# A change to a kernel

A Trainium2 kernel in Tile for eight cores. Each change is traced through the code before it is run; then its result is given, and at the end why.

## The inputs

From the reference program:

~~~python
D_MODEL = 1024
BATCH = 1
SEQ = 512
DEPTH = 1
HEAD_DIM = 64
MIX_WIDTH = D_MODEL
RWKV_WIDTH = MIX_WIDTH // 2
FOX_WIDTH = MIX_WIDTH - RWKV_WIDTH
RWKV_HEADS = RWKV_WIDTH // HEAD_DIM
FOX_HEADS = FOX_WIDTH // HEAD_DIM
DECAY_LORA = 64
AAA_LORA = 64
GATE_LORA = 128
RWKV_IN = 3 * RWKV_WIDTH + DECAY_LORA + AAA_LORA + GATE_LORA
FOX_IN = 3 * FOX_WIDTH + FOX_HEADS
IN_WIDTH = RWKV_IN + FOX_IN
RWKV_SPLITS = [RWKV_WIDTH, 2 * RWKV_WIDTH, 3 * RWKV_WIDTH,
               3 * RWKV_WIDTH + DECAY_LORA, 3 * RWKV_WIDTH + DECAY_LORA + AAA_LORA]
FOX_SPLITS = [FOX_WIDTH, 2 * FOX_WIDTH, 3 * FOX_WIDTH]
Q_BLOCK = 128
N_EXPERTS = 32
TOP_K = 4
D_FF = D_MODEL
MOE_BLOCK = 128
SWIGLU_ALPHA = 1.702
SWIGLU_LIMIT = 7.0
RMS_EPS = 1e-5
RWKV_GN_EPS = 64e-5
kernel_name = "hymba_rwkv7_fox_moe_layer"
~~~

The reference program's inputs, by name, type and shape, before any split over the cores:

~~~text
x: bfloat16 [1, 512, 1024]
attn_norm_g: bfloat16 [1, 1024]
w_in: bfloat16 [1, 1024, 3336]
rwkv_mu: bfloat16 [1, 1792]
rwkv_w0: bfloat16 [1, 512]
rwkv_w_up: bfloat16 [1, 64, 512]
rwkv_a0: bfloat16 [1, 512]
rwkv_a_up: bfloat16 [1, 64, 512]
rwkv_g_up: bfloat16 [1, 128, 512]
rwkv_k_k: bfloat16 [1, 512]
rwkv_k_a: bfloat16 [1, 512]
rwkv_r_k: bfloat16 [1, 8, 64]
rwkv_ln_w: bfloat16 [1, 512]
rwkv_ln_b: bfloat16 [1, 512]
fox_f_bias: bfloat16 [1, 8]
fox_out_g: bfloat16 [1, 512]
w_out: bfloat16 [1, 1024, 1024]
ffn_norm_g: bfloat16 [1, 1024]
router_w: bfloat16 [1, 1024, 32]
router_b: bfloat16 [1, 32]
expert_w1: bfloat16 [1, 32, 1024, 2048]
expert_b1: bfloat16 [1, 32, 2048]
expert_w2: bfloat16 [1, 32, 1024, 1024]
expert_b2: bfloat16 [1, 32, 1024]
final_norm_g: bfloat16 [1024]
~~~

## The kernel

This version passes the check below. Parts that the changes do not touch are left out, as marked.

~~~python
import numpy as np
from concourse import bass, mybir
F32 = mybir.dt.float32
F16 = mybir.dt.float16
BF = mybir.dt.bfloat16
I32 = mybir.dt.int32
AF = mybir.ActivationFunctionType
OP = mybir.AluOpType
AX = mybir.AxisListType
GROUPS = [list(range(8))]
CAP = 96
SCALE_LN = 2.0 ** 30
DEC = float(np.exp(-0.5))
def input_shard_spec():
    m = ("core_a", "core_b", "hbm")
    return {
        "rwkv_w0": (None, m),
        "rwkv_w_up": (None, None, m),
        "rwkv_a0": (None, m),
        "rwkv_a_up": (None, None, m),
        "rwkv_g_up": (None, None, m),
        "rwkv_k_k": (None, m),
# ... lines 23 to 32 left out
def kernel(tc, ins, outs):
    nc = tc.nc
    V, A, G, PE, SP = nc.vector, nc.scalar, nc.gpsimd, nc.tensor, nc.sync
    out = outs[0]
    LO, HI = slice(0, 64), slice(64, 128)
    const = tc.alloc_tile_pool(name="const", bufs=1)
    wp = tc.alloc_tile_pool(name="wp", bufs=8)
    psum = tc.alloc_tile_pool(name="ps", bufs=7, space=bass.MemoryType.PSUM)
    def bank(shape, dt=F32, name="bk"):
        return psum.tile(shape, dt, tag="b", name=name)
    wbank = psum.tile([128, 512], F32, tag="warm", bufs=1, name="wbank")
    def warm(lhsT, rhs, n=1):
        sz = rhs.free_size() if hasattr(rhs, "free_size") else rhs.shape[-1]
        m = lhsT.shape[-1]
        for _ in range(n):
            i = PE.matmul(wbank[0:m, 0:sz], lhsT, rhs, start=True, stop=True)
        return i
    def wslot(shape, dt=BF, name="ws"):
        return wp.tile(shape, dt, tag="w", name=name)
    def ct(shape, dt, name):
        return const.tile(shape, dt, name=name)
    def act(o, i, f, **kw):
        return A.activation(o, i, f, **kw)
# ... lines 56 to 63 left out
    NR = 16
# ... lines 65 to 71 left out
    FX = 1792
# ... lines 73 to 75 left out
    A.dma_start(out=agr[:], in_=ins["attn_norm_g"][0:1, :].rearrange("o (k c) -> (o k) c", c=128))
    SP.dma_start(out=w_sb[:, :, 256:512], in_=wsrc[:, :, 1536:1792])
    mu = ins["rwkv_mu"]
    A.dma_start(out=prow[3:5, :], in_=mu[0:1, 1536:1792].rearrange("o (g c) -> (o g) c", c=128))
# ... lines 80 to 82 left out
    SP.dma_start(out=pr3[0:3, 0, :], in_=mu3[:, bass.ds(pid * 64, 64)])
    SP.dma_start(out=pr3[0:3, 1, :], in_=mu3[:, bass.ds(pid * 64, 64)])
    for dst, base in ((128, 512), (0, 0), (576, 1024), (512, FX), (640, FX + 512), (768, FX + 1024)):
        SP.dma_start(out=w_sb[:, :, dst:dst + 64], in_=wsrc[:, :, bass.ds(pid * 64 + base, 64)])
    with nc.allow_non_contiguous_dma(reason="one gate column"):
        SP.dma_start(out=w_sb[:, :, 832:833], in_=wsrc[:, :, bass.ds(pid + (FX + 1536), 1)])
# ... lines 89 to 111 left out
    eps_rms = ct([128, 1], F32, "eps_rms")
# ... lines 113 to 117 left out
    for _ in range(22):
# ... lines 119 to 124 left out
    pool_a = tc.alloc_tile_pool(name="pa", bufs=1)
    def f32t(name):
        return pool_a.tile([128, 512], F32, tag="F", bufs=11, name=name)
    def h16t(name, dt=F16):
        return pool_a.tile([128, 512], dt, tag="H", bufs=15, name=name)
    def half(name, dt=F16):
        return pool_a.tile([128, 256], dt, tag="Q", bufs=10, name=name)
# ... lines 132 to 136 left out
    for b in range(4):
        lr = pool_a.tile([128, 1], F32, tag="lr", bufs=4, name="lr")
# ... lines 139 to 166 left out
    msk = pool_a.tile([128, 4, 128], BF, name="msk")
# ... lines 168 to 208 left out
    def proj(c):
        p = bank([128, 512], F32, f"pu{c}")
        for k in range(8):
            last_mm[0] = PE.matmul(p[:], w_sb[:, k, c * 128:(c + 1) * 128], hT[:, k, :], start=k == 0, stop=k == 7)
        return p
    def shift(p, mc, name, hs=slice(0, 128)):
        u = f32t(name)
        act(u[hs, :], p[hs, :], AF.Identity, scale=omu[hs, mc:mc + 1])
        V.scalar_tensor_tensor(u[hs, 1:512], p[hs, 0:511], pc[hs, mc:mc + 1], u[hs, 1:512], op0=OP.mult, op1=OP.add)
        return u
    def recip1p(e, o, hs=slice(0, 128)):
        V.tensor_scalar(e[hs, :], e[hs, :], 1.0, 2.0 ** 62, op0=OP.add, op1=OP.min)
        act(e[hs, :], e[hs, :], AF.Ln)
        act(o[hs, :], e[hs, :], AF.Exp, scale=-1.0)
# ... lines 223 to 265 left out
    WC = pool_a.tile([128, 4], F32, name="WC")
# ... lines 267 to 269 left out
    AR = pool_a.tile([128, 4, 2, 128], F32, name="AR")
# ... lines 271 to 273 left out
    KB = f32t("KB")
# ... lines 275 to 277 left out
    KE = f32t("KE")
    V.tensor_mul(KE[:], KB[:], E2[:])
    u_v = shift(p_vq, 2, "u_v", HI)
    qT = pool_a.tile([128, 512], F16, name="qT")
    kT = pool_a.tile([128, 512], F16, name="kT")
# ... lines 283 to 291 left out
    fl = pool_a.tile([128, 4], F32, name="fl")
    V.tensor_scalar(fl[:], pvt[:, :, 64], fb[:], None, op0=OP.add)
    fa = pool_a.tile([128, 4], F32, name="fa")
    act(fa[:], fl[:], AF.Abs)
    act(fa[:], fa[:], AF.Exp, scale=-1.0)
    act(fa[:], fa[:], AF.Ln, bias=1.0)
    lf = pool_a.tile([128, 4], F32, name="lf")
    V.scalar_tensor_tensor(lf[:], fl[:], 0.0, fa[:], op0=OP.min, op1=OP.subtract)
    fv = pool_a.tile([128, 4, 64], F16, name="fv")
    act(fv[:], pvt[:, :, 0:64], AF.Copy)
    p_fk = proj(5)
    act(kT[LO, :], p_fk[LO, :], AF.Copy)
    p_gl = proj(3)
    ptt = bank([1, 4], F32, "ptt")
    PE.matmul(ptt[:], ones32[:, 0:1], lf[:], start=True, stop=True)
    tsc = pool_a.tile([1, 4], F32, name="tsc")
    V.tensor_tensor_scan(tsc[:], ones32[0:1, 0:4], ptt[:], 0.0, op0=OP.mult, op1=OP.add)
    V.tensor_add(lf[0:1, 1:4], lf[0:1, 1:4], tsc[0:1, 0:3])
    for _ in range(3):
        wi = warm(w_sb[:, 0, 384:512], hT[:, 0, :], 1)
        tc.add_manual_dep(wi.ins, last_mm[0].ins.name, mybir.DependencyInfo(mybir.DependencyClass.NoSync, mybir.DependencyReason.DATA) if hasattr(mybir.DependencyClass, "NoSync") else mybir.DependencyInfo(mybir.DependencyClass.Sync, mybir.DependencyReason.DATA), reason="after the projections")
    kbe = h16t("kbe")
    V.tensor_mul(kbe.rearrange("p (c t) -> p c t", c=4), KE.rearrange("p (c t) -> p c t", c=4), WC[:].unsqueeze(2).to_broadcast([128, 4, 128]))
    va = h16t("va")
    act(va[LO, :].rearrange("p (c t) -> p c t", c=4), AR[LO, :, 0, :], AF.Copy)
    act(va[HI, :], u_v[HI, :], AF.Copy)
    rho16 = h16t("rho16")
    G.tensor_copy(rho16[LO, :].rearrange("p (c t) -> p c t", c=4), AR[LO, :, 1, :])
    NT = h16t("NT")
    N_ = h16t("N_")
    EnT = h16t("EnT")
    BT = h16t("BT")
    DT = h16t("DT")
    def as3(t):
        return t.rearrange("p (c t) -> p c t", c=4)
# ... lines 327 to 330 left out
    paes = []
    for hv in range(2):
        pae = bank([128, 2, 2, 128], F32, "pae")
        for j in range(2):
            c = 2 * hv + j
            PE.matmul(pae[:, j].rearrange("p a t -> p (a t)"), KE[HI, c * 128:(c + 1) * 128], AR[HI, c, :, :].rearrange("p a t -> p (a t)"), start=True, stop=True)
        paes.append(pae)
    bd_ev = [None, None]
    def nt_half(hv):
        V.tensor_mul(as3(NT)[:, 2 * hv:2 * hv + 2, :], paes[hv][:, :, 0, :], mAE[:, 0, :].unsqueeze(1).to_broadcast([128, 2, 128]))
    def en_half(hv):
        V.tensor_mul(as3(EnT)[:, 2 * hv:2 * hv + 2, :], paes[hv][:, :, 1, :], mAE[:, 1, :].unsqueeze(1).to_broadcast([128, 2, 128]))
    def bc4(m, n=4):
        return m[:].unsqueeze(1).to_broadcast([128, n, 128])
    tok = pool_a.tile([128, 4, 256], F16, name="tok")
    def tokens(hv):
        pt = bank([128, 2, 256], F32, "pt")
        for j in range(2):
            c = 2 * hv + j
            PE.matmul(pt[:, j, 0:128], va[:, c * 128:(c + 1) * 128], cmat[:], start=True, stop=True)
            PE.matmul(pt[:, j, 128:256], kbe[:, c * 128:(c + 1) * 128], sgn[:], start=True, stop=True)
        return lambda: act(tok[:, 2 * hv:2 * hv + 2, :], pt[:], AF.Copy)
    XB = h16t("XB")
    def pairs_bd(hv):
        pbd = bank([128, 2, 2, 128], F32, "pbd")
        for j in range(2):
            c = 2 * hv + j
            PE.matmul(pbd[:, j].rearrange("p a t -> p (a t)"), KE[LO, c * 128:(c + 1) * 128], AR[LO, c, :, :].rearrange("p a t -> p (a t)"), start=True, stop=True)
        def ev():
            V.tensor_mul(as3(BT)[:, 2 * hv:2 * hv + 2, :], pbd[:, :, 0, :], mBD[:, 0, :].unsqueeze(1).to_broadcast([128, 2, 128]))
            V.tensor_mul(as3(DT)[:, 2 * hv:2 * hv + 2, :], pbd[:, :, 1, :], mBD[:, 1, :].unsqueeze(1).to_broadcast([128, 2, 128]))
        return ev
    def make_xb():
        pBV = bank([128, 4, 64], F32, "pBV")
        for c in range(4):
            PE.matmul(pBV[:, c, :], BT[:, c * 128:(c + 1) * 128], tok[:, c, 64:128], start=True, stop=True)
        def ev():
            V.tensor_copy(as3(XB)[:, :, 64:128], pBV[:])
            G.tensor_copy(as3(XB)[:, :, 0:64], tok[:, :, 0:64])
        return ev
    mix = ct([128, 512], F16, "mix")
    lsum = pool_a.tile([128, 4], F32, name="lsum")
    oss = pool_a.tile([128, 4], F32, name="oss")
    osb = pool_a.tile([128, 4, 64], F32, name="osb")
    Pfs = {}
    def fox_score(j):
        n = 128 * (j + 1)
        pS = bank([128, 512], F32, "pS")
        if j:
            PE.matmul(pS[:, 0:n - 128], qT[:, j * 128:(j + 1) * 128], kT[:, 0:n - 128], start=True, stop=True)
        PE.matmul(pS[:, n - 128:n], qT[:, j * 128:(j + 1) * 128], kT[:, n - 128:n], start=True, stop=False)
        PE.matmul(pS[:, n - 128:n], identb[:], cneg[:], start=False, stop=True)
        def ev():
            nm = pool_a.tile([128, 1], F32, tag="nm", bufs=2, name="nm")
            V.tensor_reduce(nm[:], pS[:, 0:n], axis=AX.X, op=OP.max, negate=True)
            Pf = h16t("Pf")
            act(Pf[:, 0:n], pS[:, 0:n], AF.Exp, bias=nm[:], accum_out=lsum[:, j:j + 1])
            Pfs[j] = Pf
        return ev
    PTs = {}
    def fox_tr(j):
        n = 128 * (j + 1)
        Pf = Pfs[j]
        pPT = bank([128, 512], F16, "pPT")
        for i in range(j + 1):
            PE.transpose(pPT[:, i * 128:(i + 1) * 128], Pf[:, i * 128:(i + 1) * 128], ident16[:])
        def ev():
            PT = h16t("PT")
            V.tensor_copy(PT[:, 0:n], pPT[:, 0:n])
            PTs[j] = PT
        return ev
    def fox_out(j):
        PT = PTs[j]
        po = bank([128, 64], F32, "po")
        for i in range(j + 1):
            PE.matmul(po[:], PT[:, i * 128:(i + 1) * 128], fv[:, i, :], start=i == 0, stop=i == j)
        def ev():
            oj = pool_a.tile([128, 64], BF, tag="oj", bufs=2, name="oj")
            act(oj[:], po[:], AF.Square, accum_out=oss[:, j:j + 1])
            act(osb[:, j, :], po[:], AF.Copy)
        return ev
    def fox_end():
        l2 = pool_a.tile([128, 4], F32, name="l2")
        V.scalar_tensor_tensor(l2[:], lsum[:], 64e-5, lsum[:], op0=OP.mult, op1=OP.mult)
        V.tensor_add(l2[:], l2[:], oss[:])
        act(l2[:], l2[:], AF.Ln, scale=1.0 / 64.0)
        act(l2[:], l2[:], AF.Exp, scale=-0.5)
        o16 = pool_a.tile([128, 4, 64], F16, name="o16")
        V.tensor_mul(o16[:], osb[:], l2[:].unsqueeze(2).to_broadcast([128, 4, 64]))
        st["o16"] = o16
    def fox_end2():
        o16 = st["o16"]
        pOT = bank([64, 512], F16, "pOT")
        for j in range(4):
            PE.transpose(pOT[:, j * 128:(j + 1) * 128], o16[:, j, :], ident16[:])
        V.tensor_scalar(mix[LO, :], pOT[:], pc[LO, 12:13], None, op0=OP.mult)
    st = {}
    def gate1():
        st["ug"] = u_g = shift(p_gl, 4, "u_g")
    def gate1b():
        u_g = st["ug"]
        eg = f32t("eg")
        act(eg[:], u_g[:], AF.Exp, scale=-1.0)
        sg = h16t("sg")
        recip1p(eg, sg)
        st["sg"] = sg
        rkk = h16t("rkk", F16)
        V.scalar_tensor_tensor(rkk[LO, :], u_r[LO, :], pc[LO, 9:10], KB[LO, :], op0=OP.mult, op1=OP.mult)
        st["rkk"] = rkk
    def gate2():
        pg = bank([128, 512], F32, "pg")
        PE.matmul(pg[:], gup[:], st["sg"][:], start=True, stop=True)
        pb = bank([128, 512], F32, "pb")
        PE.matmul(pb[:], ones16[LO, :], st["rkk"][LO, :], start=True, stop=True)
        def ev():
            g1 = f32t("g1")
            g2 = f32t("g2")
            V.tensor_mul(g2[HI, :], u_v[HI, :], pb[HI, :])
            act(g1[HI, :], pg[HI, :], AF.Copy, scale=pc[HI, 10:11])
            V.scalar_tensor_tensor(g2[HI, :], g2[HI, :], pc[HI, 11:12], pg[HI, :], op0=OP.add, op1=OP.mult)
            st["g1"], st["g2"] = g1, g2
        return ev
    gate1()
    for hv in range(2):
        bd_ev[hv] = pairs_bd(hv)
    def hs(h):
        return slice(256 * h, 256 * h + 256)
    def as2(t):
        return t.rearrange("p (c t) -> p c t", c=2)
    nto = {}
    for z in (2, 4, 8, 16, 32, 64):
        nto[z] = pool_a.tile([128, 512], F16, name=f"nto{z}")
    def mk_nto(z, E):
        E.tensor_mul(as3(nto[z]), as3(NT), bc4(off[z]))
# ... lines 465 to 484 left out
    fill = {
        2: [lambda: tokens(0), lambda: tokens(1)],
        4: [lambda: bd_ev[0], lambda: fox_score(0), lambda: fox_score(1)],
        8: [lambda: bd_ev[1], lambda: fox_tr(0), lambda: fox_score(2)],
        16: [lambda: make_xb(), lambda: fox_tr(1), lambda: fox_out(0), lambda: fox_score(3)],
        32: [lambda: fox_tr(2), lambda: fox_out(1), gate2],
        64: [lambda: fox_tr(3), lambda: fox_out(2)],
    }
    for z in (2, 4, 8, 16, 32, 64):
        Xs = []
        for h in range(2):
# ... lines 496 to 498 left out
            X = half("X")
            if h == 0:
                act(X[:], pX[:], AF.Copy)
            else:
                V.tensor_copy(X[:], pX[:])
            Xs.append(X)
        evs = [f() for f in fill[z]]
        for h in range(2):
            X = Xs[h]
            if z < 64:
                pT = bank([128, 256], F32, "pT")
                for j in range(2):
                    cj = slice(j * 128, (j + 1) * 128)
                    PE.matmul(pT[:, cj], ident16[:], Ts[h][:, cj], start=True, stop=False)
                    PE.matmul(pT[:, cj], TTs[h][:, cj], X[:, cj], start=False, stop=True)
                Tn = half("Tn")
                act(Tn[:], pT[:], AF.Copy)
                Ts[h] = Tn
            pTT = bank([128, 256], F32, "pTT")
            for j in range(2):
                cj = slice(j * 128, (j + 1) * 128)
                PE.matmul(pTT[:, cj], X[:, cj], TTs[h][:, cj], start=True, stop=True)
            TTn = half("TTn") if z < 64 else TTfin[:, hs(h)]
            V.tensor_add(TTn[:] if z < 64 else TTn, pTT[:], TTs[h][:])
            TTs[h] = TTn
        for f in evs:
            f()
        if z == 2:
            act(kT[64:65, :], pcum[:], AF.Copy, scale=-1.0)
            V.scalar_tensor_tensor(kT[96:97, :], pcum[:], -1.0, kT[64:65, :], op0=OP.mult, op1=OP.subtract)
    TT = TTfin
    pP = bank([128, 512], F32, "pP")
    Pm = h16t("Pm")
    for h in range(2):
        for j in range(2):
            c = 2 * h + j
            cs = slice(c * 128, (c + 1) * 128)
            PE.matmul(pP[:, cs], TT[:, cs], XB[:, cs], start=True, stop=True)
    act(Pm[:, hs(0)], pP[:, hs(0)], AF.Copy)
    V.tensor_copy(Pm[:, hs(1)], pP[:, hs(1)])
    dW = pool_a.tile([64, 2, 64], F32, name="dW")
    for j in range(2):
        G.tensor_scalar(dW[:, j, :], ident32[LO, LO], WC[LO, j + 1:j + 2], None, op0=OP.mult)
    pG = bank([64, 2, 64], F32, "pG")
    Ms = pool_a.tile([64, 3, 64], F16, name="Ms")
    GT = pool_a.tile([64, 2, 64], F16, name="GT")
    pM = {}
    def m_part(c):
        pM[c] = bank([64, 64], F32, "pM")
        PE.matmul(pM[c][:], tok[:, c, 128:192], tok[:, c, 64:128], start=True, stop=False)
        PE.matmul(pM[c][:], tok[:, c, 192:256], Pm[:, c * 128 + 64:(c + 1) * 128], start=False, stop=c == 0)
    zer = pool_a.tile([128, 64], F16, name="zer")
    V.memset(zer[:], 0.0)
    chain = [None]
    def mm(o, l, r, start, stop):
        i = PE.matmul(o, l, r, start=start, stop=stop)
        if chain[0] is not None:
            tc.add_manual_dep(i.ins, chain[0].ins.name, mybir.DependencyInfo(mybir.DependencyClass.NoSync, mybir.DependencyReason.DATA), reason="order")
        chain[0] = i
    def m_two(c):
        pM[c] = bank([64, 64], F32, "pM")
        mm(pM[c][:], tok[:, c, 128:192], tok[:, c, 64:128], True, False)
        mm(pM[c][:], tok[:, c, 192:256], Pm[:, c * 128 + 64:(c + 1) * 128], False, c == 0)
    pY = bank([128, 512], F32, "pY")
    pRY = bank([128, 512], F32, "pRY")
    def ry(c):
        mm(pRY[:, c * 128:(c + 1) * 128], Pm[:, c * 128:(c + 1) * 128], EnT[:, c * 128:(c + 1) * 128], True, True)
    def de(c):
        cs = slice(c * 128, (c + 1) * 128)
        mm(pY[HI, cs], tok[:, c, 64:128], DT[:, cs], False, False)
        mm(pY[HI, cs], Pm[:, c * 128 + 64:(c + 1) * 128], EnT[:, cs], False, False)
    Rm = h16t("Rm")
    m_two(0)
    act(Ms[:, 0, :], pM[0][:], AF.Copy)
    for j in range(2):
        mm(pG[:, j, :], Pm[:, (j + 1) * 128:(j + 1) * 128 + 64], tok[:, j + 1, 192:256], True, True)
        V.tensor_add(GT[:, j, :], pG[:, j, :], dW[:, j, :]) if False else None
    V.tensor_add(GT[:], pG[:], dW[:])
    m_two(1)
    for c in range(4):
        ry(c)
    mm(pM[1][:], GT[:, 0, :], Ms[:, 0, :], False, True)
    act(Ms[:, 1, :], pM[1][:], AF.Copy)
    for h in (hs(0), hs(1)):
        V.tensor_add(Rm[LO, h], pRY[LO, h], rho16[LO, h])
    m_two(2)
    mm(pY[HI, :], zer[:], EnT[:], True, False)
    mm(pM[2][:], GT[:, 1, :], Ms[:, 1, :], False, True)
    act(Ms[:, 2, :], pM[2][:], AF.Copy)
    for c in range(4):
        de(c)
    for c in range(1, 4):
        mm(pY[HI, c * 128:(c + 1) * 128], Ms[:, c - 1, :], Rm[LO, c * 128:(c + 1) * 128], False, c == 3)
    ysq = h16t("ysq", BF)
    G.memset(ysq[LO, :], 0.0)
    pvar = bank([128, 512], F32, "pvar")
    rs = f32t("rs")
    g1, g2 = st["g1"], st["g2"]
    for c in (1, 3):
        if c % 2 == 1:
            h = hs(c // 2)
            act(ysq[HI, h], pY[HI, h], AF.Square)
            V.tensor_mul(g1[HI, h], g1[HI, h], pY[HI, h])
    fox_out(3)()
    fox_end()
    for h in (hs(0), hs(1)):
        PE.matmul(pvar[:, h], o64b[HI, :], ysq[HI, h], start=True, stop=True)
    fox_end2()
    for h in (hs(0), hs(1)):
        act(rs[HI, h], pvar[HI, h], AF.Ln, bias=eps_gn[HI, :])
    for h in (hs(0), hs(1)):
        act(rs[HI, h], rs[HI, h], AF.Exp, scale=-0.5)
        V.tensor_mul(rs[HI, h], rs[HI, h], g1[HI, h])
        V.tensor_add(mix[HI, h], rs[HI, h], g2[HI, h])
    warm(ident16[:], ysq[:], 6)
    pool_a.release()
    wo_sb = wslot([128, 8, 1024], BF, "wo_sb")
    dmas = []
    gdep = []
    def wdma(o, i):
        d = SP.dma_start(out=o, in_=i)
        if len(dmas) >= 4:
            tc.add_manual_dep(d.ins, dmas[-4].ins.name, mybir.DependencyInfo(mybir.DependencyClass.Sync, mybir.DependencyReason.DATA), reason="pace")
        if gdep:
            tc.add_manual_dep(d.ins, gdep[0].ins.name, mybir.DependencyInfo(mybir.DependencyClass.Sync, mybir.DependencyReason.DATA), reason="after exchange")
        dmas.append(d)
    wosrc = ins["w_out"][0]
    for half, base in ((0, 512), (1, 0)):
        for q in range(2):
            wdma(wo_sb[half * 64:half * 64 + 64, 4 * q:4 * q + 4, :],
                 wosrc[base + q * 256:base + q * 256 + 256, :].rearrange("(c p) d -> p c d", p=64))
    w1s = ins["expert_w1"][0]
    w2s = ins["expert_w2"][0]
    def load_expert(e, dma, part=0):
        s1 = w1s[e].rearrange("(k p) f -> p k f", p=128)
        s2 = w2s[e].rearrange("(k p) f -> p k f", p=128)
        res = []
        for hv in range(2):
            if hv == 0 and part == 2:
                continue
            t = wslot([128, 4, 2048], BF, f"w1_{hv}")
            for k in range(4):
                dma(t[:, k, :], s1[:, 4 * hv + k, :])
            res.append(t)
            if part == 1:
                return res
        t = wslot([128, 8, 1024], BF, "w2")
        for k in range(4):
            dma(t[:, 2 * k:2 * k + 2, :], s2[:, 2 * k:2 * k + 2, :])
        res.append(t)
        return res
    wts = {}
    for e in range(2):
        wts[e] = load_expert(e, wdma)
    rwb = ct([128, 8, 32], BF, "rwb")
    G.dma_start(out=rwb[:], in_=ins["router_w"][0].rearrange("(k p) e -> p k e", p=128))
    rbb = ct([64, 32], BF, "rbb")
    G.dma_start(out=rbb[:], in_=ins["router_b"][0].partition_broadcast(64))
    b1r = ct([32, 256], BF, "b1r")
    G.dma_start(out=b1r[:], in_=ins["expert_b1"][0].rearrange("e (j c) -> (e j) c", c=256))
    rw32 = ct([128, 8, 32], F32, "rw32")
    G.tensor_copy(rw32[:], rwb[:])
    pb1 = bank([128, 2, 32], BF, "pb1")
    b1r3 = b1r.rearrange("r (p t) -> r p t", t=2)
    b1d = ct([32, 2, 128], BF, "b1d")
    for t in range(2):
        G.tensor_copy(b1d[:, t, :], b1r3[:, :, t])
        PE.transpose(pb1[:, t, :], b1d[:, t, :], identb[0:32, 0:32])
    b1c = ct([128, 2, 32], F32, "b1c")
    V.tensor_copy(b1c[:, 0, :], pb1[:, 0, :])
    V.tensor_scalar(b1c[:, 1, :], pb1[:, 1, :], 1.0, None, op0=OP.add)
    iot32 = ct([128, CAP], F32, "iot32")
    G.iota(iot32[:], pattern=[[1, CAP]], base=1, channel_multiplier=0, allow_small_or_imprecise_dtypes=True)
    pm = tc.alloc_tile_pool(name="pm", bufs=1)
    xo = pm.tile([64, 1024], BF, name="xo")
    pidG = G.partition_id()
    G.dma_start(out=xo[:], in_=ins["x"][0, bass.ds(pidG * 64, 64), :])
    gff = pm.tile([64, 1024], BF, name="gff")
    A.dma_start(out=gff[:], in_=ins["ffn_norm_g"][0].partition_broadcast(64))
    gfin = pm.tile([64, 1024], BF, name="gfin")
    A.dma_start(out=gfin[:], in_=ins["final_norm_g"][:].partition_broadcast(64))
    mixA = ct([128, 8, 64], F16, "mixA")
    warm(ident16[:], mix[:, 0:256], 6)
    with tc.collective(replica_groups=GROUPS, shared_outs=[mixA[:]], sems=1) as cc:
        (recv,) = cc.sems
        n = cc.remote_dma_broadcast_einops(mixA[:], mix[:], remote_sem=recv, rearrange="R p (S t) -> S p R t")
        cc.wait_inc(recv, 16, acquire=[mixA[:]])
    warm(ident16[:], mix[:], 1)
    id2 = pm.tile([128, 128], F16, name="id2")
    V.tensor_copy(id2[:], ident16[:])
    sel = pm.tile([128, 4, 64], F16, name="sel")
    V.memset(sel[:], 0.0)
    for b in range(4):
        s4 = id2.rearrange("p (r a) -> p a r", a=16)
        with nc.allow_low_precision("exact 0/1"):
            V.tensor_reduce(sel[:, b, :].rearrange("p (a f) -> p a f", f=4)[:, :, b], s4, axis=AX.X, op=OP.add)
    h2all = pm.tile([128, 4, 1024], F16, name="h2all")
    gall = pm.tile([128, 4, 4], F32, name="gall")
    x2 = pm.tile([64, 1024], F32, name="x2")
    OT = pm.tile([128, 3, 1024], F16, name="OT")
    ROWS = {0: [(0, 96, 0, 0)], 1: [(0, 32, 96, 0), (32, 64, 0, 1)],
# ... lines 700 to 703 left out
    xg = pm.tile([64, 1024], F32, tag="big", bufs=1, name="xg")
    for h in range(2):
        hs = slice(h * 512, (h + 1) * 512)
        for c in range(8):
            pxm = PE.matmul(px[h][:], mixA[:, c, :], wo_sb[:, c, hs], start=c == 0, stop=c == 7)
            pxf = pxf or pxm
        V.tensor_add(x2[:, hs], px[h][:], xo[:, hs])
        sj = pm.tile([64, 512], BF, tag="sj", bufs=1, name="sj")
        act(sj[:], x2[:, hs], AF.Square, accum_out=s2[:, h:h + 1])
        V.tensor_mul(xg[:, hs], x2[:, hs], gff[:, hs])
    gdep.append(pxf)
    wts[2] = load_expert(2, wdma, part=1)
    gdep.clear()
    r2 = ct([64, 1], F32, "r2")
    V.tensor_add(r2[:], s2[:, 0:1], s2[:, 1:2])
    act(r2[:], r2[:], AF.Ln, scale=1.0 / 1024.0, bias=eps_rms[LO, :])
    act(r2[:], r2[:], AF.Exp, scale=-0.5)
    b2r = pm.tile([32, 1024], BF, name="b2r")
    G.dma_start(out=b2r[:], in_=ins["expert_b2"][0])
    h2 = pm.tile([64, 1024], F16, name="h2")
    V.tensor_scalar(h2[:, 0:512], xg[:, 0:512], r2[:], None, op0=OP.mult)
    act(h2[:, 512:1024], xg[:, 512:1024], AF.Copy, scale=r2[:])
    with tc.collective(replica_groups=GROUPS, shared_outs=[h2all[:], gall[:]], sems=2) as cc:
        r_h, r_g = cc.sems
        cc.remote_dma_broadcast_einops(h2all[:], h2[:], remote_sem=r_h, repeat="R (a b) d -> S (R a) b d", sizes={"a": 16})
        xgT = pm.tile([128, 8, 64], F32, name="xgT")
        pxT = bank([128, 8, 64], F32, "pxT")
        for k in range(8):
            PE.transpose(pxT[:, k, :], xg[:, k * 128:(k + 1) * 128], ident32[LO, LO])
        V.tensor_copy(xgT[:], pxT[:])
        pl = bank([64, 32], F32, "pl")
        for k in range(8):
            PE.matmul(pl[:], xgT[:, k, :], rw32[:, k, :], start=k == 0, stop=k == 7)
        lg = pm.tile([64, 32], F32, name="lg")
        V.scalar_tensor_tensor(lg[:], pl[:], r2[:], rbb[:], op0=OP.mult, op1=OP.add)
        m8 = pm.tile([64, 8], F32, name="m8")
        V.max(m8[:], lg[:])
        nm1 = pm.tile([64, 1], F32, name="nm1")
        V.tensor_scalar(nm1[:], m8[:, 0:1], -1.0, None, op0=OP.mult)
        eg2 = pm.tile([64, 32], F32, name="eg2")
        act(eg2[:], lg[:], AF.Exp, bias=nm1[:])
        gm = pm.tile([64, 32], F32, name="gm")
        gs = pm.tile([64, 1], F32, name="gs")
        V.scalar_tensor_tensor(gm[:], lg[:], m8[:, 3:4], eg2[:], op0=OP.is_ge, op1=OP.mult, accum_out=gs[:])
        V.reciprocal(gs[:], gs[:])
        V.tensor_scalar(gm[:], gm[:], gs[:], None, op0=OP.mult)
        cc.remote_dma_broadcast_einops(gall[:], gm[:], remote_sem=r_g, rearrange="R (a b) (S e) -> S (R a) b e", sizes={"a": 16, "e": 4})
        cc.wait_inc(r_g, 16, acquire=[gall[:]])
        cc.wait_inc(r_h, 16, acquire=[h2all[:]])
    def add_b2():
        gm16 = pm.tile([64, 32], F16, name="gm16")
        G.tensor_copy(gm16[:], gm[:])
        pgm = bank([32, 64], F16, "pgm")
        PE.transpose(pgm[:], gm16[:], ident16[LO, LO])
        gmT = pm.tile([32, 64], F16, name="gmT")
        act(gmT[:], pgm[:], AF.Copy)
        for h in range(2):
            hs = slice(h * 512, (h + 1) * 512)
            pb2 = bank([64, 512], F32, "pb2")
            PE.matmul(pb2[:], gmT[:], b2r[:, hs], start=True, stop=True)
            V.tensor_add(x2[:, hs], x2[:, hs], pb2[:])
    g16 = pm.tile([128, 4, 4], F16, name="g16")
    g16c = V.tensor_copy(g16[:], gall[:])
    mk = pm.tile([128, 4, 4], BF, name="mk")
    V.tensor_scalar(mk[:], gall[:], 0.0, None, op0=OP.is_gt)
    prk = bank([128, 4, 4], F32, "prk")
    for b in range(4):
        for b2 in range(b + 1):
            lmm = PE.matmul(prk[:, b, :], ltb[:] if b2 == b else onesb[:], mk[:, b2, :], start=b2 == 0, stop=b2 == b)
    rk = pm.tile([128, 4, 4], F32, name="rk")
    V.scalar_tensor_tensor(rk[:], prk[:], 1.0, mk[:], op0=OP.add, op1=OP.mult)
    for q in range(2):
        wi = warm(ident16[:], h2all[:, 1 + q, 0:512], 1)
        tc.add_manual_dep(wi.ins, lmm.ins.name, mybir.DependencyInfo(mybir.DependencyClass.NoSync, mybir.DependencyReason.DATA), reason="after the ranks")
    Pall = pm.tile([128, 4, 384], F16, name="Pall")
    Pg = pm.tile([128, 4, 384], F16, name="Pg")
    def build_P(e):
        es = slice(CAP * e, CAP * e + CAP)
        V.tensor_tensor(Pall[:, :, es], iot32[:].unsqueeze(1).to_broadcast([128, 4, CAP]),
                        rk[:, :, e].unsqueeze(2).to_broadcast([128, 4, CAP]), op=OP.is_equal)
        return Pall[:, :, es]
    def build_Pg(e):
        es = slice(CAP * e, CAP * e + CAP)
        G.tensor_tensor(Pg[:, :, es], Pall[:, :, es], g16[:, :, e].unsqueeze(2).to_broadcast([128, 4, CAP]), op=OP.mult)
    def gather(P):
        XgT = pm.tile([128, 8, CAP], F16, tag="XgT", bufs=2, name="XgT")
        for hv in range(2):
            p = bank([128, 4, CAP], F32, "pgx")
            for k4 in range(4):
                k = hv * 4 + k4
                for b in range(4):
                    PE.matmul(p[:, k4, :], h2all[:, b, k * 128:(k + 1) * 128], P[:, b, 0:CAP], start=b == 0, stop=b == 3)
            act(XgT[:, hv * 4:hv * 4 + 4, :], p[:], AF.Copy)
        return XgT
    PgT = pm.tile([128, 3, 512], F16, name="PgT")
    def transp_P(i):
        p = bank([128, 512], F16, "ppt")
        for b in range(4):
            PE.transpose(p[:, b * 128:(b + 1) * 128], Pg[:, b, 128 * i:128 * i + 128], ident16[:])
        act(PgT[:, i, :], p[:], AF.Copy)
    def ffn1(e, XgT, w):
        aT = pm.tile([128, 8, 128], F16, tag=f"aT{e % 2}", bufs=1, name="aT")
        for lo, hi in ((0, 0), (64, 96), (32, 64), (0, 32))[e:e + 1]:
            if hi > lo:
                G.memset(aT[:, :, lo:hi], 0.0)
        for hv in range(2):
            glu = pm.tile([128, 4, CAP], F32, tag="glu", bufs=1, name="glu")
            lin = pm.tile([128, 4, CAP], F32, tag="lin", bufs=1, name="lin")
            sig = pm.tile([128, 4, CAP], F32, tag="sig", bufs=1, name="sig")
            for i in range(2):
                p = bank([128, 4, CAP], F32, "ph")
                for q in range(2):
                    j = hv * 4 + i * 2 + q
                    for t in range(2):
                        for k in range(8):
                            PE.matmul(p[:, 2 * t + q, :], w[k // 4][:, k % 4, j * 256 + t:(j + 1) * 256:2], XgT[:, k, :], start=k == 0, stop=k == 7)
                for q in range(2):
                    j = hv * 4 + i * 2 + q
                    V.tensor_scalar(glu[:, 2 * i + q, :], p[:, q, :], b1c[:, 0, e * 8 + j:e * 8 + j + 1], 7.0, op0=OP.add, op1=OP.min)
                    V.tensor_scalar(lin[:, 2 * i + q, :], p[:, 2 + q, :], b1c[:, 1, e * 8 + j:e * 8 + j + 1], -6.0, op0=OP.add, op1=OP.max)
            act(sig[:], glu[:], AF.Exp, scale=-1.702)
            V.scalar_tensor_tensor(lin[:], lin[:], 8.0, glu[:], op0=OP.min, op1=OP.mult)
            V.tensor_scalar(sig[:], sig[:], 1.0, 2.0 ** 62, op0=OP.add, op1=OP.min)
            act(sig[:], sig[:], AF.Ln)
            act(sig[:], sig[:], AF.Exp, scale=-1.0)
            for s0, n, r0, _ in (ROWS[e] if e in (1, 2) else [(0, CAP, 0 if e == 0 else 32, 0)]):
                V.tensor_mul(aT[:, hv * 4:hv * 4 + 4, r0:r0 + n], lin[:, :, s0:s0 + n], sig[:, :, s0:s0 + n])
        return aT
    def ffn2(e, aT, w2):
        m = CAP if e == 0 else 128
        for h in range(2):
            hs = slice(h * 512, (h + 1) * 512)
            p = bank([128, 512], F32, "po2")
            for j in range(8):
                PE.matmul(p[0:m, :], aT[:, j, 0:m], w2[:, j, hs], start=j == 0, stop=j == 7)
            for q, (s0, n, r0, ti) in enumerate(ROWS[e]):
                if q == 0:
                    act(OT[r0:r0 + n, ti, hs], p[r0:r0 + n, :], AF.Copy)
                else:
                    V.tensor_copy(OT[r0:r0 + n, ti, hs], p[r0:r0 + n, :])
    gdep.append(g16c)
    wts[2] += load_expert(2, wdma, part=2)
    wts[3] = load_expert(3, wdma)
    gdep.clear()
    Ps = [build_P(e) for e in range(4)]
    for e in range(4):
        build_Pg(e)
    Xg, aTs = {}, {}
    Xg[0] = gather(Ps[0])
    aTs[0] = ffn1(0, Xg[0], wts[0])
    add_b2()
    pcn = bank([128, 4], F32, "pcn")
    for b in range(4):
        PE.matmul(pcn[:], onesb[:], mk[:, b, :], start=b == 0, stop=b == 3)
    cmax = pm.tile([128, 1], F32, name="cmax")
    V.tensor_reduce(cmax[:], pcn[:], axis=AX.X, op=OP.max)
    npf = pm.tile([128, 1], F32, name="npf")
    thr = pm.tile([128, 5], F32, name="thr")
    for i in range(5):
        G.memset(thr[:, i:i + 1], float(CAP * (i + 1)))
    cmp5 = pm.tile([128, 5], F32, name="cmp5")
    V.tensor_scalar(cmp5[:], thr[:], cmax[:], None, op0=OP.is_lt)
    V.tensor_reduce(npf[:], cmp5[:], axis=AX.X, op=OP.add)
    npi = pm.tile([128, 1], I32, name="npi")
    V.tensor_copy(npi[:], npf[:])
    for e in range(4):
        if e < 3:
            Xg[e + 1] = gather(Ps[e + 1])
            transp_P(e)
            aTs[e + 1] = ffn1(e + 1, Xg[e + 1], wts[e + 1])
        ffn2(e, aTs[e], wts[e][2])
    y16 = wslot([128, 4, 1024], F16, "y16")
    for h in range(2):
        for b in range(4):
            p = bank([128, 512], F32, "py")
            for i in range(3):
                PE.matmul(p[:], PgT[:, i, b * 128:(b + 1) * 128], OT[:, i, h * 512:(h + 1) * 512], start=i == 0, stop=i == 2)
            o = y16[:, b, h * 512:(h + 1) * 512]
            if b % 2 == 0:
                act(o, p[:], AF.Copy)
            else:
                V.tensor_copy(o, p[:])
    nrep = nc.values_load(npi[0:1, 0:1], min_val=0, max_val=5)
    with tc.If(nrep > 0, preferred_fallthrough_block=False):
        with tc.For_i(0, nrep, 1):
            V.tensor_scalar(rk[:], rk[:], float(-CAP), None, op0=OP.add)
            for e in range(4):
                w = load_expert(e, lambda o, i: SP.dma_start(out=o, in_=i))
                X = gather(build_P(e))
                build_Pg(e)
                a_ = ffn1(e, X, w)
                ffn2(e, a_, w[2])
            for i in range(3):
                transp_P(i)
            for b in range(4):
                for h in range(2):
                    p = bank([128, 512], F32, "py")
                    for i in range(3):
                        PE.matmul(p[:], PgT[:, i, b * 128:(b + 1) * 128], OT[:, i, h * 512:(h + 1) * 512], start=i == 0, stop=i == 2)
                    o = y16[:, b, h * 512:(h + 1) * 512]
                    V.tensor_add(o, o, p[:])
    z = wslot([128, 4, 1024], F16, "z")
    oall = wslot([128, 4, 1024], BF, "oall")
    s3 = ct([64, 2], F32, "s3")
    x3 = pm.tile([64, 1024], F32, tag="big", bufs=1, name="x3")
    x3g = pm.tile([64, 1024], F32, tag="big2", bufs=1, name="x3g")
    with tc.collective(replica_groups=GROUPS, shared_outs=[z[:]], sems=2) as cc:
        rz = cc.sems
        for h in range(2):
            hs = slice(h * 512, (h + 1) * 512)
            cc.remote_dma_broadcast_einops(z[:, :, hs], y16[:, :, hs], remote_sem=rz[h], rearrange="R (S a) b d -> S (R a) b d")
        for h in range(2):
            hs = slice(h * 512, (h + 1) * 512)
            cc.wait_inc(rz[h], 16, acquire=[z[:, :, hs]])
            p = bank([64, 512], F32, "pz")
            for b in range(4):
                PE.matmul(p[:], sel[:, b, :], z[:, b, hs], start=b == 0, stop=b == 3)
            V.tensor_add(x3[:, hs], p[:], x2[:, hs])
            sj = pm.tile([64, 512], BF, tag="sj", bufs=1, name="sj")
            act(sj[:], x3[:, hs], AF.Square, accum_out=s3[:, h:h + 1])
            V.tensor_mul(x3g[:, hs], x3[:, hs], gfin[:, hs])
    r3 = ct([64, 1], F32, "r3")
    V.tensor_add(r3[:], s3[:, 0:1], s3[:, 1:2])
    act(r3[:], r3[:], AF.Ln, scale=1.0 / 1024.0, bias=eps_rms[LO, :])
    act(r3[:], r3[:], AF.Exp, scale=-0.5)
    ob = pm.tile([64, 1024], BF, name="ob")
    V.tensor_scalar(ob[:, 0:512], x3g[:, 0:512], r3[:], None, op0=OP.mult)
    act(ob[:, 512:1024], x3g[:, 512:1024], AF.Copy, scale=r3[:])
    od = out[0].rearrange("(p b) d -> p b d", b=4)
    with tc.collective(replica_groups=GROUPS, shared_outs=[oall[:]], sems=2) as cc:
        ro = cc.sems
        for h in range(2):
            hs = slice(h * 512, (h + 1) * 512)
            cc.remote_dma_broadcast_einops(oall[:, :, hs], ob[:, hs], remote_sem=ro[h], repeat="R (a b) d -> S (R a) b d", sizes={"a": 16})
        for h in range(2):
            hs = slice(h * 512, (h + 1) * 512)
            cc.wait_inc(ro[h], 16, acquire=[oall[:, :, hs]])
            (SP if h == 0 else A).dma_start(out=od[:, :, hs], in_=oall[:, :, hs])
    pm.release()
    psum.release()
    wp.release()
    const.release()
~~~

## The check

Each version is built for the chip and then run in the instruction-level simulator with its race detector on. The run must end, and the outputs must be finite and agree with the reference within bounds. A version can fail by a data race, a semaphore race, a deadlock, NaN or inf, wrong values, a read of memory that it has not written, or a refusal by the build. The simulator fills memory that was never written with NaN and refuses most reads of bytes that still belong to an earlier tile. Tile gives a tile its slot at its first write; tiles of one tag take their slots in the order in which the code first writes them, while other ready work may be reordered; a deadlock over slots is found when the kernel is built. The race detector takes semaphore waits and drains, with what follows from them, as order. Queue order serves between TensorE's matmuls and transposes, except in the row-tile case below; on another engine it does not order a compute instruction's write after an earlier compute instruction's read, whatever the distance. It also counts as data races, when nothing orders them, two engines on one PSUM bank and 32-partition quadrant, reads included; two matmuls from different row tiles of one tiling mode into one bank and quadrant; and two Pool instructions in which different Q7 cores both read or both write the same 16 partitions, the cores being counted from each operand's start partition. A wait on an engine's compute instruction covers its earlier compute instructions. Most reads of SBUF or PSUM bytes last written under another tensor's name are refused, padding included.

## Change 1, to the kernel above

~~~diff
--- before.py
+++ after.py
@@ -629,20 +629,20 @@
                  wosrc[base + q * 256:base + q * 256 + 256, :].rearrange("(c p) d -> p c d", p=64))
     w1s = ins["expert_w1"][0]
     w2s = ins["expert_w2"][0]
-    def load_expert(e, dma, part=0):
+    def load_expert(e, dma, part=0, into=None):
         s1 = w1s[e].rearrange("(k p) f -> p k f", p=128)
         s2 = w2s[e].rearrange("(k p) f -> p k f", p=128)
         res = []
         for hv in range(2):
             if hv == 0 and part == 2:
                 continue
-            t = wslot([128, 4, 2048], BF, f"w1_{hv}")
+            t = into[hv] if into else wslot([128, 4, 2048], BF, f"w1_{hv}")
             for k in range(4):
                 dma(t[:, k, :], s1[:, 4 * hv + k, :])
             res.append(t)
             if part == 1:
                 return res
-        t = wslot([128, 8, 1024], BF, "w2")
+        t = into[2] if into else wslot([128, 8, 1024], BF, "w2")
         for k in range(4):
             dma(t[:, 2 * k:2 * k + 2, :], s2[:, 2 * k:2 * k + 2, :])
         res.append(t)
@@ -829,9 +829,9 @@
             for s0, n, r0, _ in (ROWS[e] if e in (1, 2) else [(0, CAP, 0 if e == 0 else 32, 0)]):
                 V.tensor_mul(aT[:, hv * 4:hv * 4 + 4, r0:r0 + n], lin[:, :, s0:s0 + n], sig[:, :, s0:s0 + n])
         return aT
-    def ffn2(e, aT, w2):
+    def ffn2(e, aT, w2, halves=(0, 1)):
         m = CAP if e == 0 else 128
-        for h in range(2):
+        for h in halves:
             hs = slice(h * 512, (h + 1) * 512)
             p = bank([128, 512], F32, "po2")
             for j in range(8):
@@ -841,6 +841,20 @@
                     act(OT[r0:r0 + n, ti, hs], p[r0:r0 + n, :], AF.Copy)
                 else:
                     V.tensor_copy(OT[r0:r0 + n, ti, hs], p[r0:r0 + n, :])
+    def combine(y, h, add=False):
+        hs = slice(h * 512, (h + 1) * 512)
+        ps = [bank([128, 512], F32, "py") for _ in range(4)]
+        for b in range(4):
+            for i in range(2):
+                PE.matmul(ps[b][:], PgT[:, i, b * 128:(b + 1) * 128], OT[:, i, hs], start=i == 0, stop=False)
+        for b in range(4):
+            PE.matmul(ps[b][:], PgT[:, 2, b * 128:(b + 1) * 128], OT[:, 2, hs], start=False, stop=True)
+            if add:
+                V.tensor_add(y[:, b, hs], y[:, b, hs], ps[b][:])
+            elif b % 2 == 0:
+                act(y[:, b, hs], ps[b][:], AF.Copy)
+            else:
+                V.tensor_copy(y[:, b, hs], ps[b][:])
     gdep.append(g16c)
     wts[2] += load_expert(2, wdma, part=2)
     wts[3] = load_expert(3, wdma)
@@ -864,81 +878,82 @@
     cmp5 = pm.tile([128, 5], F32, name="cmp5")
     V.tensor_scalar(cmp5[:], thr[:], cmax[:], None, op0=OP.is_lt)
     V.tensor_reduce(npf[:], cmp5[:], axis=AX.X, op=OP.add)
+    npall = pm.tile([128, 8, 1], F32, name="npall")
+    with tc.collective(replica_groups=GROUPS, shared_outs=[npall[:]], sems=1) as cc:
+        (rn,) = cc.sems
+        cc.remote_dma_broadcast_einops(npall[:], npf[:], remote_sem=rn, repeat="R p f -> S p R f")
+        cc.wait_inc(rn, 16, acquire=[npall[:]])
     npi = pm.tile([128, 1], I32, name="npi")
-    V.tensor_copy(npi[:], npf[:])
     for e in range(4):
         if e < 3:
             Xg[e + 1] = gather(Ps[e + 1])
             transp_P(e)
             aTs[e + 1] = ffn1(e + 1, Xg[e + 1], wts[e + 1])
-        ffn2(e, aTs[e], wts[e][2])
+        if e < 3:
+            ffn2(e, aTs[e], wts[e][2])
     y16 = wslot([128, 4, 1024], F16, "y16")
+    z = wslot([128, 4, 1024], F16, "z")
+    oall = wslot([128, 4, 1024], BF, "oall")
+    s3 = ct([64, 2], F32, "s3")
+    r3 = ct([64, 1], F32, "r3")
+    x3 = pm.tile([64, 1024], F32, tag="big", bufs=1, name="x3")
+    x3g = pm.tile([64, 1024], F32, tag="big2", bufs=1, name="x3g")
+    ob = pm.tile([64, 1024], BF, name="ob")
+    od = out[0].rearrange("(p b) d -> p b d", b=4)
+    def finish(y16, acc, x3):
+        with tc.collective(replica_groups=GROUPS, shared_outs=[z[:]], sems=2) as cc:
+            rz = cc.sems
+            for h in range(2):
+                hs = slice(h * 512, (h + 1) * 512)
+                cc.remote_dma_broadcast_einops(z[:, :, hs], y16[:, :, hs], remote_sem=rz[h], rearrange="R (S a) b d -> S (R a) b d")
+            for h in range(2):
+                hs = slice(h * 512, (h + 1) * 512)
+                cc.wait_inc(rz[h], 16, acquire=[z[:, :, hs]])
+                p = bank([64, 512], F32, "pz")
+                for b in range(4):
+                    PE.matmul(p[:], sel[:, b, :], z[:, b, hs], start=b == 0, stop=b == 3)
+                V.tensor_add(x3[:, hs], p[:], acc[:, hs])
+                sj = pm.tile([64, 512], BF, tag="sj", bufs=1, name="sj")
+                act(sj[:], x3[:, hs], AF.Square, accum_out=s3[:, h:h + 1])
+                V.tensor_mul(x3g[:, hs], x3[:, hs], gfin[:, hs])
+        V.tensor_add(r3[:], s3[:, 0:1], s3[:, 1:2])
+        act(r3[:], r3[:], AF.Ln, scale=1.0 / 1024.0, bias=eps_rms[LO, :])
+        act(r3[:], r3[:], AF.Exp, scale=-0.5)
+        V.tensor_scalar(ob[:, 0:512], x3g[:, 0:512], r3[:], None, op0=OP.mult)
+        act(ob[:, 512:1024], x3g[:, 512:1024], AF.Copy, scale=r3[:])
+        with tc.collective(replica_groups=GROUPS, shared_outs=[oall[:]], sems=2) as cc:
+            ro = cc.sems
+            for h in range(2):
+                hs = slice(h * 512, (h + 1) * 512)
+                cc.remote_dma_broadcast_einops(oall[:, :, hs], ob[:, hs], remote_sem=ro[h], repeat="R (a b) d -> S (R a) b d", sizes={"a": 16})
+            for h in range(2):
+                hs = slice(h * 512, (h + 1) * 512)
+                cc.wait_inc(ro[h], 16, acquire=[oall[:, :, hs]])
+                (SP if h == 0 else A).dma_start(out=od[:, :, hs], in_=oall[:, :, hs])
     for h in range(2):
-        for b in range(4):
-            p = bank([128, 512], F32, "py")
-            for i in range(3):
-                PE.matmul(p[:], PgT[:, i, b * 128:(b + 1) * 128], OT[:, i, h * 512:(h + 1) * 512], start=i == 0, stop=i == 2)
-            o = y16[:, b, h * 512:(h + 1) * 512]
-            if b % 2 == 0:
-                act(o, p[:], AF.Copy)
-            else:
-                V.tensor_copy(o, p[:])
+        ffn2(3, aTs[3], wts[3][2], halves=(h,))
+        combine(y16, h)
+    V.tensor_reduce(npf[:], npall.rearrange("p r f -> p (r f)"), axis=AX.X, op=OP.max)
+    V.tensor_copy(npi[:], npf[:])
+    finish(y16, x2, x3)
     nrep = nc.values_load(npi[0:1, 0:1], min_val=0, max_val=5)
     with tc.If(nrep > 0, preferred_fallthrough_block=False):
+        yx = oall.bitcast(F16)
+        V.memset(yx[:], 0.0)
+        wr = [wslot([128, 4, 2048], BF, f"wr{i}") for i in range(2)] + [wslot([128, 8, 1024], BF, "wr2")]
         with tc.For_i(0, nrep, 1):
             V.tensor_scalar(rk[:], rk[:], float(-CAP), None, op0=OP.add)
             for e in range(4):
-                w = load_expert(e, lambda o, i: SP.dma_start(out=o, in_=i))
+                w = load_expert(e, lambda o, i: SP.dma_start(out=o, in_=i), into=wr)
                 X = gather(build_P(e))
                 build_Pg(e)
                 a_ = ffn1(e, X, w)
                 ffn2(e, a_, w[2])
             for i in range(3):
                 transp_P(i)
-            for b in range(4):
-                for h in range(2):
-                    p = bank([128, 512], F32, "py")
-                    for i in range(3):
-                        PE.matmul(p[:], PgT[:, i, b * 128:(b + 1) * 128], OT[:, i, h * 512:(h + 1) * 512], start=i == 0, stop=i == 2)
-                    o = y16[:, b, h * 512:(h + 1) * 512]
-                    V.tensor_add(o, o, p[:])
-    z = wslot([128, 4, 1024], F16, "z")
-    oall = wslot([128, 4, 1024], BF, "oall")
-    s3 = ct([64, 2], F32, "s3")
-    x3 = pm.tile([64, 1024], F32, tag="big", bufs=1, name="x3")
-    x3g = pm.tile([64, 1024], F32, tag="big2", bufs=1, name="x3g")
-    with tc.collective(replica_groups=GROUPS, shared_outs=[z[:]], sems=2) as cc:
-        rz = cc.sems
-        for h in range(2):
-            hs = slice(h * 512, (h + 1) * 512)
-            cc.remote_dma_broadcast_einops(z[:, :, hs], y16[:, :, hs], remote_sem=rz[h], rearrange="R (S a) b d -> S (R a) b d")
-        for h in range(2):
-            hs = slice(h * 512, (h + 1) * 512)
-            cc.wait_inc(rz[h], 16, acquire=[z[:, :, hs]])
-            p = bank([64, 512], F32, "pz")
-            for b in range(4):
-                PE.matmul(p[:], sel[:, b, :], z[:, b, hs], start=b == 0, stop=b == 3)
-            V.tensor_add(x3[:, hs], p[:], x2[:, hs])
-            sj = pm.tile([64, 512], BF, tag="sj", bufs=1, name="sj")
-            act(sj[:], x3[:, hs], AF.Square, accum_out=s3[:, h:h + 1])
-            V.tensor_mul(x3g[:, hs], x3[:, hs], gfin[:, hs])
-    r3 = ct([64, 1], F32, "r3")
-    V.tensor_add(r3[:], s3[:, 0:1], s3[:, 1:2])
-    act(r3[:], r3[:], AF.Ln, scale=1.0 / 1024.0, bias=eps_rms[LO, :])
-    act(r3[:], r3[:], AF.Exp, scale=-0.5)
-    ob = pm.tile([64, 1024], BF, name="ob")
-    V.tensor_scalar(ob[:, 0:512], x3g[:, 0:512], r3[:], None, op0=OP.mult)
-    act(ob[:, 512:1024], x3g[:, 512:1024], AF.Copy, scale=r3[:])
-    od = out[0].rearrange("(p b) d -> p b d", b=4)
-    with tc.collective(replica_groups=GROUPS, shared_outs=[oall[:]], sems=2) as cc:
-        ro = cc.sems
-        for h in range(2):
-            hs = slice(h * 512, (h + 1) * 512)
-            cc.remote_dma_broadcast_einops(oall[:, :, hs], ob[:, hs], remote_sem=ro[h], repeat="R (a b) d -> S (R a) b d", sizes={"a": 16})
-        for h in range(2):
-            hs = slice(h * 512, (h + 1) * 512)
-            cc.wait_inc(ro[h], 16, acquire=[oall[:, :, hs]])
-            (SP if h == 0 else A).dma_start(out=od[:, :, hs], in_=oall[:, :, hs])
+            for h in range(2):
+                combine(yx, h, add=True)
+        finish(yx, x3, x2)
     pm.release()
     psum.release()
     wp.release()
~~~

### Trace

1. The hunks, in order.
   - `load_expert` gains `into`, so its three targets may be given tiles.
   - `ffn2` gains `halves`.
   - `combine(y, h, add)` is new. It uses four `"b"` banks and reads `PgT` and `OT`.
   - `npall` [128, 8, 1] and a one-semaphore collective are new, and the `npi` copy moves later.
   - `ffn2(3)` leaves the expert loop. `z`, `oall`, `s3`, `r3`, `x3`, `x3g`, `ob` and `od` are created earlier.
   - `finish(y16, acc, x3)` holds the two closing collectives. It runs once before the branch and again inside `tc.If`.
   - In the branch, `yx` is `oall` viewed as F16, `wr` is three weight tiles, and the loop accumulates into `yx` instead of `y16`.

2. `combine`: four tiles are created and first written in the order b = 0..3 by `start=i == 0`. For b = 0 the i = 0 and i = 1 matmuls run, then the other banks, then `PgT[:, 2, ...]` with `stop=True`. Does splitting a group this way lose partial sums? Each tile is [128, 512] F32, 2 KiB, a whole bank. The Trainium skill's PSUM page limits a clearing first matmul to its own bank and quadrants, so the other three starts leave this group's bits alone. All three terms are summed.

3. Bank slots: there are seven `"b"` buffers. `combine(y16, 0)` takes four, the next `ffn2` half takes one, and `combine(y16, 1)` takes four more. The last of those need banks back from the first four. Each of those is freed by a copy that needs only its own i = 2 matmul, traced earlier. No later matmul is needed to free an earlier bank, so no cycle forms.

4. Are `OT` and `PgT` complete at the first `combine`? `transp_P(0)`, `(1)` and `(2)` run at e = 0, 1, 2, after all four `build_Pg`. `ffn2` runs in full for experts 0, 1, 2. For h = 0, `ffn2(3, ..., halves=(0,))` writes columns 0:512 and `combine` reads `OT[:, i, 0:512]`; for h = 1 the same holds for 512:1024. Every column is written before it is read.

5. `npall`: source `npf[:]` is [128, 1] and the pattern `"R p f -> S p R f"` gives [128, 8, 1], matching the tile. Eight senders fill eight columns and `cc.wait_inc(rn, 16, acquire=[npall[:]])` precedes the read, with the count the other broadcasts use. `npall.rearrange("p r f -> p (r f)")` reduces eight values to one per partition. The result overwrites `npf`, which the send read. Can the overwrite pass that send? It is a read by a traced instruction on the same tile, so a write-after-read dependency is generated. It also reads `npall`, after the wait. `npf` is finite and at most 5, so `npi` is legal for `values_load`.

6. Do the cores agree on the branch? `cmax` comes from `onesb` matmuls over each core's own experts, so the local counts differ. The branch now holds collectives, and a core that skipped them would strand its peers. `nrep` is loaded from the maximum over all eight columns, so each core reads the same number. A core with fewer ranks than the maximum runs extra trips: `rk` minus 96 each time matches nothing in 1..96, `Pall` is zero, so `Pg` and its contribution are zero. The activations in those trips come from biases and are finite, so zero times them is zero.

7. Weight slots: eight buffers of tag `"w"`, each 16 KiB. In the printed part come `wo_sb`, twelve expert tiles, then `y16`, `z`, `oall`, `wr0`, `wr1`, `wr2`, created and first written in that order. `y16` needs a slot while `wts[3]` is live, but expert 0, 1 and 2 weights have had their last readers traced before it. In the branch `z`, `oall` and three `wr` are live, five of eight; `y16` has had its last reader in the first `finish`. No slot waits on a later tile. Whether an earlier tile of this tag lies in the left-out lines does not alter this.

8. `wr` reuse: expert e + 1 writes the tiles that e's matmuls read. Those are write-after-read pairs on the same tiles, tracked inside the body; the back edge is a full barrier for e = 3 to e = 0 of the next trip. Shapes [128, 4, 2048] and [128, 8, 1024] match the DMA slices. The tiles are created outside the loop and first written in it; every trip writes them before reading.

9. `yx`: `oall` is BF and F16 has the same width, so [128, 4, 1024] stays. Who last touched those bytes? The first `finish` receives `oall` and two DMAs send it to `od`. `V.memset(yx[:], 0.0)` must wait for both DMA reads, and does if the view stays the same tile, as a bitcast of it should. `combine(yx, h, add=True)` then reads bytes written under `yx`. In the second `finish`, `yx` is sent to `z`, then peers write `oall`. Could a peer write before this core's `yx` send has read it? The second collective names `oall` in `shared_outs`, so its readiness follows earlier accesses to that tile; besides, no peer reaches that send before its `z` waits see this core's data for both halves. The `z` arrival from this core follows the read of the part of `yx` sent to that peer; it is the first route that orders it.

10. Other memory reused by the second `finish`: `z` was read by `sel` matmuls in the first, and is listed in `shared_outs` again. `ob`, `s3`, `r3` and `x3g` are rewritten by local engines after tracked readers. `od` in DRAM is written twice, but the memset already waited for the first DMAs, whose full completion count means the data landed, so the second writes follow.

11. Values: first pass gives `x3 = z sum + x2`. The second has `acc = x3` and target `x2`, so `x2 = overflow sum + x3`, then the norm is redone and both halves are stored again. No expert output is counted twice, since `yx` begins at zero. With `nrep` 0 the first store is final. `x2` is last read as `acc` before it is rewritten.

12. Space and legality: `npall` adds 32 bytes a partition; the other tiles move or share existing tags. `memset` is VectorE on SBUF, and `tensor_add` has one PSUM input. GpSimd gets no PSUM operand. The remaining doubt is whether the builder takes a collective inside `tc.If`; nothing printed settles that, and the Trainium skill does not say.

13. Weighing: no certain fault was found. The riskiest access is the local use of `oall` as `yx` between two remote fills; `shared_outs=[oall[:]]` closes it, and the uniform `nrep` closes the hang. A pass is the forecast, with a build refusal or a race over the aliased view as the residual risk.

Verdict before the run: it passes the check (chance of passing: 69 in 100).

### Result

The version passed the check.

## Why change 1 passed

A near version deadlocked:

~~~text
concourse.bass_interp.DeadlockException: Deadlock detected!
Tile w1_0_2299 (needed by I-2286, BassTileLoopBlock from kernel.py::942) is waiting for a slot of tag 'w' of pool 'wp' (bufs=8); only 3 of that tag's slots are held (by oall_2163, y16_2161, z_2162), but this control-flow block can't start until as many are free as its body uses.
If the tiles on a line above must be live at the same time, raise bufs= for their tag or give some of them another tag.
Core 0, ins I-3336, InstRemoteDMABroadcastHostgenTriggerAnt from kernel.py::908 deadlocked waiting for instruction I-3309, InstTensorTensor from kernel.py::853 to complete in instruction I-3336
[cut]
~~~

From that version to this one (the hunks that bear on the fault; 2 others are left out):

~~~diff
--- before.py
+++ after.py
@@ -630,5 +630,5 @@
     w1s = ins["expert_w1"][0]
     w2s = ins["expert_w2"][0]
-    def load_expert(e, dma, part=0):
+    def load_expert(e, dma, part=0, into=None):
         s1 = w1s[e].rearrange("(k p) f -> p k f", p=128)
         s2 = w2s[e].rearrange("(k p) f -> p k f", p=128)
@@ -637,5 +637,5 @@
             if hv == 0 and part == 2:
                 continue
-            t = wslot([128, 4, 2048], BF, f"w1_{hv}")
+            t = into[hv] if into else wslot([128, 4, 2048], BF, f"w1_{hv}")
             for k in range(4):
                 dma(t[:, k, :], s1[:, 4 * hv + k, :])
@@ -643,5 +643,5 @@
             if part == 1:
                 return res
-        t = wslot([128, 8, 1024], BF, "w2")
+        t = into[2] if into else wslot([128, 8, 1024], BF, "w2")
         for k in range(4):
             dma(t[:, 2 * k:2 * k + 2, :], s2[:, 2 * k:2 * k + 2, :])
@@ -936,12 +936,14 @@
     V.tensor_reduce(npf[:], npall.rearrange("p r f -> p (r f)"), axis=AX.X, op=OP.max)
     V.tensor_copy(npi[:], npf[:])
-    finish(x2, x3)
+    finish(y16, x2, x3)
     nrep = nc.values_load(npi[0:1, 0:1], min_val=0, max_val=5)
     with tc.If(nrep > 0, preferred_fallthrough_block=False):
-        V.memset(y16[:], 0.0)
+        yx = oall.bitcast(F16)
+        V.memset(yx[:], 0.0)
+        wr = [wslot([128, 4, 2048], BF, f"wr{i}") for i in range(2)] + [wslot([128, 8, 1024], BF, "wr2")]
         with tc.For_i(0, nrep, 1):
             V.tensor_scalar(rk[:], rk[:], float(-CAP), None, op0=OP.add)
             for e in range(4):
-                w = load_expert(e, lambda o, i: SP.dma_start(out=o, in_=i))
+                w = load_expert(e, lambda o, i: SP.dma_start(out=o, in_=i), into=wr)
                 X = gather(build_P(e))
                 build_Pg(e)
~~~

The weakest place is the slot count of tag `"w"` (8 buffers) at `with tc.For_i(0, nrep, 1):`. The rule comes from the message: a control-flow block "can't start until as many are free as its body uses".

In the near version `load_expert` called `wslot` inside the body. With `oall`, `y16` and `z` held, 8 − 3 = 5 slots were free, and `w1_0` still could not get one. All three were live across the loop: `z` and `oall` were wanted by the second `finish`, `y16` as accumulator. The broadcast waiting on a tensor-tensor instruction is likely a consequence: the send after the loop needs its sums.

Here `wr = [wslot(...)...]` stands before the loop, and `into=wr` makes all four experts reuse three tiles, so the loop needs three weight slots, taken at their first writes inside it, where the near version created twelve weight tiles there. `yx = oall.bitcast(F16)` also lets `y16` end at the first `finish`. Held or needed by the loop: `z`, `oall` and three `wr`, five of 8, or six if `y16` still counted. By that count `into=wr` alone would do (not run).

The kernel before the change allocated in the loop too. It was protected because `z` and `oall` were first written after the loop, so of these three only `y16` was held and 7 slots were free.

On a chip. No chip run of this version is shown, and a pass in the simulator leaves that open.

The trace in hindsight. The forecast was right. Step 7 decided it: `z`, `oall` and three `wr` make five of eight, a correct recount. It reached the room without the loop's condition that the body's slots be free before it starts; step 8 saw that expert e + 1 writes the tiles of e but not why that matters. Step 4's claim that `OT` is complete rests partly on `ROWS`, whose later entries are left out. Step 12's open doubt is settled: the build takes collectives inside `tc.If`. Step 9's doubt about the bitcast view is settled for the build, and for the simulator only if the run took the branch, which is not shown. Step 6's uniform `nrep`, taken as the maximum of eight columns, holds against the code.

To carry over. When a change makes tiles of a shared tag live across a dynamic loop whose body does not use them, add the slots they hold to the number of the tag's tiles that the body uses and compare the sum with `bufs`, since the block can't start until as many are free as its body uses. Tiles allocated once before the loop and refilled inside it lower that demand.
